# A change to a kernel

A Trainium2 kernel in Tile for eight cores. Each change is traced through the code before it is run; then its result is given, and at the end why.

## The inputs

From the reference program:

~~~python
D_MODEL = 1024
BATCH = 1
SEQ = 1024
DEPTH = 1
HEAD_DIM = 64
A_HEADS = 8
A_KV = 2
A_REP = A_HEADS // A_KV
A_WINDOW = 128
A_BLOCK = 128
B_HEADS = 8
B_KV = 2
B_REP = B_HEADS // B_KV
CMP_LEN = 32
CMP_STRIDE = 16
CMP_HIDDEN = 256
SEL_BLOCK = 64
SEL_TOPN = 16
SEL_Q_CHUNK = 64
B_WINDOW = 512
B_WIN_BLOCK = 128
N_BUCKETS = 32
MAX_EXACT = 16
MAX_DIST = 128
TOTAL_HEADS = A_HEADS + B_HEADS
N_GROUPS = 4
EXPERTS_PER_GROUP = 8
N_EXPERTS = N_GROUPS * EXPERTS_PER_GROUP
TOP_K_IN_GROUP = 2
EXPERT_FF = 512
MOE_BLOCK = 128
RMS_EPS = 1e-5
NEG = -1e30
FORCE = 1e9
A_QW = A_HEADS * HEAD_DIM
A_KVW = A_KV * HEAD_DIM
B_QW = B_HEADS * HEAD_DIM
B_KVW = B_KV * HEAD_DIM
IN_SIZES = (A_QW, A_KVW, A_KVW, B_QW, B_KVW, B_KVW, B_KVW, B_KVW, B_KVW, B_KVW, 3 * B_HEADS, 2 * D_MODEL)
IN_COLS = sum(IN_SIZES)
kernel_name = "hybrid_swa_sink_nsa_hier_moe"
_drawn_inputs = setup_float32
def setup_float32(seed: int = 0) -> dict:
    key = jax.random.key(0)
    keys = iter(jax.random.split(key, 24))
    nrm = lambda shape, scale: jax.random.normal(next(keys), shape, jnp.float32) * scale
    L = DEPTH
    return {
        "x": nrm((BATCH, SEQ, D_MODEL), 1.0),
        "rel_bias": nrm((N_BUCKETS, TOTAL_HEADS), 0.5),
        "norm_mix": 1.0 + nrm((L, D_MODEL), 0.1),
        "w_in": nrm((L, D_MODEL, IN_COLS), D_MODEL ** -0.5),
        "a_sinks": nrm((L, A_HEADS), 0.5),
        "cmp_pos_k": nrm((L, CMP_LEN, HEAD_DIM), 0.5),
        "cmp_w1_k": nrm((L, CMP_LEN * HEAD_DIM, CMP_HIDDEN), (CMP_LEN * HEAD_DIM) ** -0.5),
        "cmp_w2_k": nrm((L, CMP_HIDDEN, HEAD_DIM), CMP_HIDDEN ** -0.5),
        "cmp_pos_v": nrm((L, CMP_LEN, HEAD_DIM), 0.5),
        "cmp_w1_v": nrm((L, CMP_LEN * HEAD_DIM, CMP_HIDDEN), (CMP_LEN * HEAD_DIM) ** -0.5),
        "cmp_w2_v": nrm((L, CMP_HIDDEN, HEAD_DIM), CMP_HIDDEN ** -0.5),
        "w_br_a": nrm((L, A_QW, D_MODEL), A_QW ** -0.5),
        "w_br_b": nrm((L, B_QW, D_MODEL), B_QW ** -0.5),
        "w_out": nrm((L, D_MODEL, D_MODEL), D_MODEL ** -0.5),
        "norm_ffn": 1.0 + nrm((L, D_MODEL), 0.1),
        "w_group": nrm((L, D_MODEL, N_GROUPS), D_MODEL ** -0.5),
        "b_group": nrm((L, N_GROUPS), 0.01),
        "w_expert": nrm((L, D_MODEL, N_EXPERTS), D_MODEL ** -0.5),
        "b_expert": nrm((L, N_EXPERTS), 0.01),
        "w1": nrm((L, N_EXPERTS, D_MODEL, EXPERT_FF), D_MODEL ** -0.5),
        "w3": nrm((L, N_EXPERTS, D_MODEL, EXPERT_FF), D_MODEL ** -0.5),
        "w2": nrm((L, N_EXPERTS, EXPERT_FF, D_MODEL), EXPERT_FF ** -0.5),
        "norm_final": 1.0 + nrm((D_MODEL,), 0.1),
    }
def setup_float32(seed=0):
    import zlib
    import numpy as np
    out = dict(_drawn_inputs(seed))
    spreads = {}
    factors = {'a_sinks': 6.97, 'b_group': 3.968, 'b_expert': 4.384}
    for name, (base, spread) in spreads.items():
        noise = np.random.default_rng([zlib.crc32(name.encode()), seed]).standard_normal(out[name].shape)
        drawn = base * np.exp(spread * noise) if base else spread * noise
        out[name] = __import__('jax').numpy.asarray(drawn.astype(out[name].dtype))
    for name, factor in factors.items():
        out[name] = (out[name] * factor).astype(out[name].dtype)
    return out
def setup_inputs():
    return {k: jnp.asarray(v).astype(jnp.bfloat16) for k, v in setup_float32(0).items()}
~~~

## The kernel

This version passes the check below. Parts that the changes do not touch are left out, as marked.

~~~python
import math
import ml_dtypes
import numpy as np
import concourse.bass as bass
from concourse import mybir
from concourse.libnrt import PhysicalAddress, get_dma_mask_from_physical, logical_to_physical_core_id
BF = mybir.dt.bfloat16
F32 = mybir.dt.float32
I32 = mybir.dt.int32
U32 = mybir.dt.uint32
ALU = mybir.AluOpType
ACTF = mybir.ActivationFunctionType
AX = mybir.AxisListType
GROUPS = [list(range(8))]
NEG = -1e30
EPS = 1e-5
S = 1024
D = 1024
P = 128
DBG = False
CAP = 128
LOW = 104
def input_shard_spec():
    ax = ("core_a", "core_b", "hbm")
    return {
        "w1": (None, ax, None, None),
        "w3": (None, ax, None, None),
        "w2": (None, ax, None, None),
    }
def _bf(a):
    return np.ascontiguousarray(np.asarray(a, np.float32).astype(ml_dtypes.bfloat16))
def _bucket(n):
    n = np.maximum(n, 0)
    nf = np.maximum(n, 1).astype(np.float32)
    large = 16 + (np.log(nf / np.float32(16)) / np.float32(math.log(8.0)) * 16).astype(np.int32)
    large = np.minimum(large, 31)
    return np.where(n < 16, n, large)
def _constants():
# ... lines 39 to 42 left out
    n = np.arange(384) - 127
    oh = np.zeros((33, 2, 384), np.float32)
    for which, lim in ((0, 128), (1, 10**6)):
        ok = (n >= 0) & (n < lim)
        oh[_bucket(n)[ok], which, np.arange(384)[ok]] = 1.0
        oh[32, which, ~ok] = NEG
    full = np.concatenate([oh, oh[:, :, ::-1]], axis=1)
    c["dist"] = _bf(full.reshape(33, 4 * 384))
    k = np.arange(128)[:, None]
# ... lines 52 to 61 left out
    c["iota"] = np.tile(np.arange(128, dtype=np.float32), (128, 1))
    c["iotab"] = _bf(np.tile(np.arange(128), (128, 1)))
# ... lines 64 to 70 left out
def kernel(tc, ins, outs):
    nc = tc.nc
    V, A, G, T, Y = nc.vector, nc.scalar, nc.gpsimd, nc.tensor, nc.sync
# ... lines 74 to 79 left out
    def dump(name, ap):
        if DBG:
            t = nc.dram_tensor("dbg_" + name, list(ap.shape), ap.dtype)
            Y.dma_start(out=t.ap() if hasattr(t, "ap") and callable(t.ap) else t[:], in_=ap)
    def bcast_row(src_row, n):
        return src_row.partition_broadcast(P)
    from contextlib import ExitStack
    with ExitStack() as top:
# ... lines 88 to 99 left out
        E = mybir.EngineType
# ... lines 101 to 105 left out
        zt = hold.tile([P, D], BF, name="zt")
        V.memset(zt[:], 0.0)
        xts = [xp.tile([P, D], BF, name="xt", bufs=8) for _ in range(8)]
        def load_x(i):
            Y.dma_start(out=xts[i][:], in_=x[0, i * P:(i + 1) * P, :])
        ident = hold.tile([P, P], BF, name="ident")
        relh = cp.tile([33, 2], BF, name="relh")
        V.memset(relh[:], 1.0)
        distoh = cp.tile([33, 768], BF, name="distoh")
        wKV = ap_.tile([P, 8, 128], BF, name="wKV")
        wQ = ap_.tile([P, 8, 128], BF, name="wQ")
        wG = ap_.tile([P, 8, 3], BF, name="wG")
        gnorm = cp.tile([8, P], BF, name="gnorm")
        gcolf = cp.tile([P, 8], F32, name="gcolf")
        g8col = cp.tile([P, 8], F32, name="g8col")
        mhalf = hold.tile([P, 8], F32, name="mhalf")
        V.memset(mhalf[:], -0.5)
        mhalf2 = cp.tile([P, 1], F32, name="mhalf2")
        onesm = hold.tile([P, P], BF, name="onesm")
        V.memset(onesm[:], 1.0)
        wrb = hold.tile([P, 8, 40], BF, name="wrb")
        V.memset(wrb[:], 0.0)
        rb_b = hold.tile([P, 40], BF, name="rb_b")
        V.memset(rb_b[:], NEG)
        def wcols(w, c0, col, n):
            Y.dma_start(out=w[:, :, c0:c0 + n], in_=w_in[0, :, bass.ds(col, n)].rearrange("(k p) c -> p k c", p=P))
        load_x(0)
        Y.dma_start(out=ident[:], in_=cd["ident"][:, :])
        load_x(1)
        Y.dma_start(out=gnorm[:], in_=ins["norm_mix"][0, :].rearrange("(k p) -> k p", p=P))
# ... lines 136 to 143 left out
        Y.dma_start(out=distoh[:], in_=cd["dist"][:, 768:1536])
        load_x(4)
        identf = hold.tile([P, P], F32, name="identf")
        Y.dma_start(out=identf[:], in_=cd["identf"][:, :])
        for i in range(5, 8):
            load_x(i)
        br = cp.tile([2, 2, 384], BF, name="br")
        scr = nc.dram_tensor("bias_rows", [2, 384], BF)
# ... lines 152 to 155 left out
        ccol_b = cp.tile([P, 1], BF, name="ccol_b")
        sink_b = cp.tile([P, 1], BF, name="sink_b")
        Y.dma_start(out=ccol_b[:], in_=ins["rel_bias"][31, bass.ds(pid + 8, 1)].partition_broadcast(P))
        Y.dma_start(out=sink_b[:], in_=ins["a_sinks"][0, bass.ds(pid, 1)].partition_broadcast(P))
        flip = cp.tile([P, P], BF, name="flip")
        m4 = cp.tile([P, P], BF, name="m4")
        posn = cp.tile([32, 128], BF, name="posn")
        cw2k = cp.tile([P, 2, 64], BF, name="cw2k")
        cw2v = cp.tile([P, 2, 64], BF, name="cw2v")
        mc = cp.tile([P, 512], BF, name="mc")
        Y.dma_start(out=flip[:], in_=cd["flip"][:, :])
        Y.dma_start(out=m4[:], in_=cd["m4"][:, :])
        Y.dma_start(out=posn[:, 0:64], in_=ins["cmp_pos_k"][0])
        Y.dma_start(out=posn[:, 64:128], in_=ins["cmp_pos_v"][0])
        Y.dma_start(out=cw2k[:], in_=ins["cmp_w2_k"][0].rearrange("(m p) d -> p m d", p=P))
        Y.dma_start(out=cw2v[:], in_=ins["cmp_w2_v"][0].rearrange("(m p) d -> p m d", p=P))
        Y.dma_start(out=mc[:], in_=cd["mc"][:, :])
        xres = hp.tile([P, D], BF, name="xres")
        gffn = hold.tile([P, D], BF, name="gffn")
        gfull = hp.tile([P, D], BF, name="gfull")
        pair = hold.tile([P, P], F32, name="pair")
        epsf = hold.tile([P, 1], F32, name="epsf")
        gfin = hold.tile([P, 512], BF, name="gfin")
        iota = hold.tile([P, P], F32, name="iota")
        iotab = hold.tile([P, P], BF, name="iotab")
        tri = hold.tile([P, P], BF, name="tri")
        tok = hold.tile([P, 8, 4, 5], BF, name="tok")
        slotc = hold.tile([P, 2], F32, name="slotc")
        gfc = hp.tile([P, 8], BF, name="gfc")
# ... lines 185 to 199 left out
        wmg = ap_.tile([P, 8, 256], BF, name="wmg")
        dgs = ap_.tile([P, 8, P], F32, name="dgs", tag="big1")
        part0 = nc.dram_tensor("moe_part0", [S + P, 512], BF)
        part1 = nc.dram_tensor("moe_part1", [S + P, 512], BF)
        hn_all = nc.dram_tensor("hn_all", [S, D], BF)
        w1s, w3s, w2s = {}, {}, {}
        nbank = [0]
        def bank(shape, dt):
            nbank[0] += 1
            if nbank[0] % 2:
                return psT.tile(shape, dt, name="st", tag="st")
            return psO.tile(shape, dt, name="ot", tag="ot")
        pw = psS.tile([P, 1024], F32, name="sp")
        def warm(n):
            for _ in range(n):
                T.matmul(pw[:, 0:512], lhsT=zt[:, 0:P], rhs=zt[:, 0:512], start=True, stop=True)
        xT = ap_.tile([P, 8, S], BF, name="xT", tag="big0")
        ss = ap_.tile([P, 8], F32, name="ss")
        rstd = ap_.tile([P, 8], F32, name="rstd")
        hrstd = ap_.tile([P, 8], F32, name="hrstd")
        rrow = ap_.tile([P, S], F32, name="rrow")
        rps = [psS.tile([P, 1024], F32, name="sp")]
        onesf = cp.tile([P, P], F32, name="onesf")
        V.memset(onesf[:], 1.0)
        junk2 = hold.tile([P, D], BF, name="junk2")
        junk3 = gffn
        def square(i):
            A.activation(out=junk2[:], in_=xts[i][:], func=ACTF.Square, scale=1.0 / 32.0, accum_out=ss[:, i:i + 1])
        def square_v(i):
            V.scalar_tensor_tensor(out=junk3[:], in0=xts[i][:], scalar=1.0 / 1024.0, in1=xts[i][:], op0=ALU.mult, op1=ALU.mult, accum_out=ss[:, i:i + 1])
        def root(i, n):
            V.tensor_scalar(out=rstd[:, i:i + n], in0=ss[:, i:i + n], scalar1=EPS, scalar2=None, op0=ALU.add)
            G.tensor_tensor(out=rstd[:, i:i + n], in0=rstd[:, i:i + n], in1=mhalf[:, 0:n], op=ALU.pow)
        def spread(i, eng):
            dg = dgs[:, i, :]
            eng.tensor_scalar(out=dg, in0=identf[:], scalar1=rstd[:, i:i + 1], scalar2=None, op0=ALU.mult)
            T.matmul(rps[i // 4][:, i % 4 * P:(i % 4 + 1) * P], lhsT=onesf[:], rhs=dg, start=True, stop=True)
        tps = {}
        def turn(i):
            tps[i] = bank([P, 8, P], BF)
            for k in range(8):
                T.transpose(out=tps[i][:, k, :], in_=xts[i][:, k * P:(k + 1) * P], identity=ident[:])
        def keep(i, eng):
            (A.copy if eng is A else V.tensor_copy)(out=xT[:, :, i * P:(i + 1) * P], in_=tps[i][:])
        qA = ap_.tile([P, S], BF, name="qA")
        qB = ap_.tile([P, S], BF, name="qB")
        kA = ap_.tile([P, S], BF, name="kA")
        kS = ap_.tile([P, S], BF, name="kS")
        kW = ap_.tile([P, S], BF, name="kW")
        kcm = ap_.tile([64, 64], BF, name="kcm")
        vcm = ap_.tile([P, P], BF, name="vcm")
        V.memset(vcm[:], 0.0)
        vA = ap_.tile([P, 8, 64], BF, name="vA")
        vS = ap_.tile([P, 8, 64], BF, name="vS")
        vW = ap_.tile([P, 8, 64], BF, name="vW")
        gate = ap_.tile([P, 8, 3], F32, name="gate")
        kck = ap_.tile([P, S + 32], BF, name="kck")
        kcv = ap_.tile([P, S + 32], BF, name="kcv")
        pay = ap_.tile([P, 1024], BF, name="pay")
        recv = wp.tile([P, 8, 1024], BF, name="recv", tag="late")
        ccol = cp.tile([P, 1], F32, name="ccol")
        sinkc = cp.tile([P, 1], F32, name="sinkc")
        nsink = cp.tile([P, 1], F32, name="nsink")
        btile = cp.tile([P, 2, 256], BF, name="btile")
        hid = ap_.tile([P, 4, 64], BF, name="hid")
        V.memset(hid[:, :, 63:64], 0.0)
        def gain(w, c0, c1):
            G.tensor_tensor(out=w[:, :, c0:c1], in0=w[:, :, c0:c1], in1=(g8col if w is wQ else gcolf)[:].unsqueeze(2).to_broadcast([P, 8, c1 - c0]), op=ALU.mult)
        def project(h, w, pp=None, ks=range(8)):
            pp = bank([P, 512], F32) if pp is None else pp
            for k in ks:
                T.matmul(pp[:], lhsT=w[:, k, :], rhs=xT[:, k, h * 512:(h + 1) * 512], start=(k == 0), stop=(k == 7))
            return pp
        def keep_rows(dst, pp, lo, n, h):
            V.tensor_tensor(out=dst, in0=pp[lo:lo + n, :], in1=rrow[lo:lo + n, h * 512:(h + 1) * 512], op=ALU.mult)
        def project_t(h, w, m):
            pv = bank([P, 512], F32)
            for i in range(4):
                for k in range(8):
                    T.matmul(pv[:, i * m:i * m + m], lhsT=xT[:, k, (4 * h + i) * P:(4 * h + i + 1) * P], rhs=w[:, k, :], start=(k == 0), stop=(k == 7))
            return pv[:, 0:4 * m].rearrange("p (i c) -> p i c", c=m)
        def keep_t(dst, pv, h, m):
            V.tensor_tensor(out=dst, in0=pv, in1=rstd[:, 4 * h:4 * h + 4].unsqueeze(2).to_broadcast([P, 4, m]), op=ALU.mult)
# ... lines 283 to 338 left out
        Y.dma_start(out=wmg[:], in_=w_in[0, :, bass.ds(pid * 256 + 2072, 256)].rearrange("(k p) c -> p k c", p=P))
# ... lines 340 to 349 left out
        def release(dst, src):
            G.tensor_copy(out=dst, in_=src)
        cw1 = ap_.tile([P, 2, 16, 256], BF, name="cw1", tag="big1")
        release(cw1[0:1, 0, 0, 0:1], pay[0:1, 0:1])
        release(cw1[0:1, 1, 0, 0:1], pay[0:1, 0:1])
        Y.dma_start(out=cw1[:, 0], in_=ins["cmp_w1_k"][0].rearrange("(l p) h -> p l h", p=P))
        Y.dma_start(out=cw1[:, 1], in_=ins["cmp_w1_v"][0].rearrange("(l p) h -> p l h", p=P))
# ... lines 357 to 376 left out
        mgs = hp.tile([P, 8, 256], BF, name="mgs", tag="mgs")
        tg = hp.tile([P, 2048], BF, name="tg")
        def merge_gate(c):
            pg = bank([P, 512], F32)
            for ii in range(2):
                for k in range(8):
                    T.matmul(pg[:, ii * 256:(ii + 1) * 256], lhsT=xT[:, k, (2 * c + ii) * P:(2 * c + ii + 1) * P], rhs=wmg[:, k, :], start=(k == 0), stop=(k == 7))
            for ii in range(2):
                A.activation(out=mgs[:, 2 * c + ii, :], in_=pg[:, ii * 256:(ii + 1) * 256], func=ACTF.Tanh, scale=hrstd[:, 2 * c + ii:2 * c + ii + 1])
# ... lines 386 to 389 left out
        for e in range(3):
            w1s[e] = wp.tile([P, 8, 512], BF, name=f"w1_{e}")
            w3s[e] = wp.tile([P, 8, 512], BF, name=f"w3_{e}")
        def load_w(e, which, src):
            t = (w1s, w2s, w3s)[which - 1][e]
            release(t[0:1, 0, 0:1], src)
            Y.dma_start(out=t[:, :, :], in_=ins[f"w{which}"][0, e].rearrange("(k p) f -> p k f", p=P))
        def load_f(e, f, src):
            release(w2s[e][0:1, f, 0:1], src)
            Y.dma_start(out=w2s[e][:, f, :], in_=ins["w2"][0, e, f * P:(f + 1) * P, :])
# ... lines 400 to 403 left out
        def slot(kd):
            return bass.ds(grp * 4 + kd, 1)
        def turn_values(kd, v):
            pt = psT.tile([P, 8, 64], BF, name="st", tag="st")
            for i in range(8):
                T.transpose(out=pt[:, i, :], in_=recv[0:64, slot(kd), i * P:(i + 1) * P], identity=ident[0:64, 0:64])
            V.tensor_copy(out=v[:], in_=pt[:])
# ... lines 411 to 418 left out
        w2p = wp.tile([P, 2, 4, D], BF, name="w2p", tag="late")
        w2s[0], w2s[1] = w2p[:, 0], w2p[:, 1]
        osend = hp.tile([P, 8, P], BF, name="osend")
        orecv = hp.tile([P, 2, 8, 64], BF, name="orecv")
        den = ap_.tile([P, 8, 3], F32, name="den")
        neg = ap_.tile([P, 8, 3], F32, name="neg")
        denA = ap_.tile([P, 8], F32, name="denA")
        negA = ap_.tile([P, 8], F32, name="negA")
        es_a = ap_.tile([P, 8], F32, name="es_a")
        def near(sp, c, n, i, q, k, hh):
            b0 = i + 1 - n // P
            T.matmul(sp[:, c:c + n], lhsT=flip[:], rhs=btile[:, hh, 256 - n:256], start=True, stop=False)
            T.matmul(sp[:, c:c + n], lhsT=q[0:64, i * P:(i + 1) * P], rhs=k[0:64, b0 * P:b0 * P + n], start=False, stop=True)
        oA = psO.tile([P, 8, 64], F32, name="ot", tag="ot")
        def a_scores(g):
            sp = psS.tile([P, 1024], F32, name="sp")
            for ii in range(4):
                i = 4 * g + ii
                if i:
                    near(sp, ii * 256, 256, i, qA, kA, 0)
                else:
                    near(sp, 0, 128, 0, qA, kA, 0)
                    near(sp, 128, 128, 0, qA, kA, 0)
# ... lines 442 to 444 left out
            pr = pTp.tile([P, 1024], BF, name="prc", bufs=2)
            for ii in range(4):
                i = 4 * g + ii
                c0 = ii * 256 + (0 if i else 128)
                A.activation(out=pr[:, c0:ii * 256 + 256], in_=sp[:, c0:ii * 256 + 256], func=ACTF.Exp, bias=negA[:, i:i + 1], accum_out=denA[:, i:i + 1])
            return pr
        def a_turn(g, pr):
            pt = psT.tile([P, 8, P], BF, name="st", tag="st")
            lo = 0 if g else 1
            for b in range(lo, 8):
                T.transpose(out=pt[:, b, :], in_=pr[:, b * P:(b + 1) * P], identity=ident[:])
            pT = pTp.tile([P, 8, P], BF, name="pT", bufs=3)
            V.tensor_copy(out=pT[:, lo:8], in_=pt[:, lo:8])
            return pT
        def a_values(g, pT):
            for ii in range(4):
                i = 4 * g + ii
                if i:
                    T.matmul(oA[:, i, :], lhsT=pT[:, 2 * ii, :], rhs=vA[:, i - 1, :], start=True, stop=False)
                T.matmul(oA[:, i, :], lhsT=pT[:, 2 * ii + 1, :], rhs=vA[:, i, :], start=(i == 0), stop=True)
        def a_end():
            A.activation(out=es_a[:], in_=negA[:], func=ACTF.Exp, bias=sinkc[:])
            V.tensor_tensor(out=denA[:], in0=denA[:], in1=es_a[:], op=ALU.add)
            V.reciprocal(out=denA[:], in_=denA[:])
            V.tensor_tensor(out=osend[:, :, 0:64], in0=oA[:], in1=denA[:].unsqueeze(2).to_broadcast([P, 8, 64]), op=ALU.mult)
        xh = ap_.tile([P, 4, 63], F32, name="xh")
        x2 = ap_.tile([P, 4, 63], F32, name="x2")
        bcol = ap_.tile([P, 4], F32, name="bcol")
        phs = {}
        def compress(kv):
            t = kcv if kv else kck
            ph = phs[kv] = psT.tile([P, 2, 65], F32, name="st", tag="st")
            for m in range(2):
                for l in range(16):
                    T.matmul(ph[:, m, :], lhsT=cw1[:, kv, l, m * 128:(m + 1) * 128], rhs=t[:, 2 * l:2 * l + 1025:16],
                             start=(l == 0), stop=(l == 15), skip_group_check=True)
            c = slice(2 * kv, 2 * kv + 2)
            V.tensor_copy(out=bcol[:, c], in_=ph[:, :, 64])
            V.tensor_tensor(out=xh[:, c, :], in0=ph[:, :, 0:63], in1=bcol[:, c].unsqueeze(2).to_broadcast([P, 2, 63]), op=ALU.add)
        def gelu2():
            V.tensor_tensor(out=x2[:], in0=xh[:], in1=xh[:], op=ALU.mult)
            V.tensor_scalar(out=x2[:], in0=x2[:], scalar1=0.044715, scalar2=1.0, op0=ALU.mult, op1=ALU.add)
            V.tensor_tensor(out=x2[:], in0=x2[:], in1=xh[:], op=ALU.mult)
            A.activation(out=x2[:], in_=x2[:], func=ACTF.Tanh, scale=math.sqrt(2.0 / math.pi))
        def gelu2_end():
            V.scalar_tensor_tensor(out=hid[:, :, 0:63], in0=x2[:], scalar=1.0, in1=xh[:], op0=ALU.add, op1=ALU.mult)
            pk = psT.tile([P, 512], F32, name="st", tag="st")
            for m in range(2):
                T.matmul(pk[0:64, 0:64], lhsT=cw2k[:, m, :], rhs=hid[:, m, :], start=(m == 0), stop=(m == 1))
            for m in range(2):
                T.matmul(pk[0:64, 64:128], lhsT=hid[:, 2 + m, :], rhs=cw2v[:, m, :], start=(m == 0), stop=(m == 1))
            V.tensor_scalar(out=kcm[:], in0=pk[0:64, 0:64], scalar1=0.5, scalar2=None, op0=ALU.mult)
            for half in range(2):
                A.activation(out=vcm[half * 64:half * 64 + 64, half * 64:half * 64 + 64], in_=pk[0:64, 64:128], func=ACTF.Copy, scale=0.5)
        pcT = ap_.tile([P, 4, P], BF, name="pcT")
        sc = ap_.tile([P, 8, 64], F32, name="sc")
        pcs = ap_.tile([P, 8, 64], BF, name="pcs")
        def compressed_scores():
            sp = psS.tile([P, 1024], F32, name="sp")
            T.matmul(sp[:, 0:512], lhsT=ident[:], rhs=mc[:], start=True, stop=False, skip_group_check=True)
            for i in range(8):
                T.matmul(sp[:, i * 64:(i + 1) * 64], lhsT=qB[0:64, i * P:(i + 1) * P], rhs=kcm[:], start=False, stop=(i == 7), skip_group_check=True)
            s3 = sp[:, 0:512].rearrange("p (i n) -> p i n", n=64)
            V.tensor_reduce(out=neg[:, :, 0], in_=s3, axis=AX.X, op=ALU.max, negate=True)
            V.tensor_scalar(out=neg[:, :, 0], in0=neg[:, :, 0], scalar1=1e20, scalar2=None, op0=ALU.min)
            V.tensor_tensor(out=sc[:], in0=s3, in1=neg[:, :, 0:1].to_broadcast([P, 8, 64]), op=ALU.add)
            A.activation(out=pcs[:], in_=sc[:], func=ACTF.Exp)
        def compressed_turn():
            V.tensor_reduce(out=den[:, :, 0], in_=pcs[:], axis=AX.X, op=ALU.add)
            V.tensor_scalar(out=den[:, :, 0], in0=den[:, :, 0], scalar1=1e-30, scalar2=None, op0=ALU.max)
            pt = psT.tile([P, 4, P], BF, name="st", tag="st")
            for c in range(4):
                T.transpose(out=pt[:, c, :], in_=pcs[:, 2 * c:2 * c + 2, :].rearrange("p i n -> p (i n)"), identity=ident[:])
            A.copy(out=pcT[:], in_=pt[:])
        def score_mm(i, k, wb, edge):
            jlo = max(0, i - wb)
            sp = psS.tile([P, 1024], F32, name="sp")
            n = 256 if i >= 1 else 128
            b0 = max(0, i - 1)
            qi = slice(i * P, (i + 1) * P)
# ... lines 525 to 527 left out
            while j < i - 1:
                take = min(i - 1 - j, 2 if col == 256 else 4)
                ed = edge and j == i - 4
                T.matmul(sp[:, col:col + take * P], lhsT=qB[0:96, qi], rhs=k[0:96, j * P:(j + take) * P], start=True, stop=not ed)
# ... lines 532 to 537 left out
        def score_exp(i, spc, bi):
            sp, col, blocks = spc
            ng = neg[:, i, bi:bi + 1]
            V.tensor_reduce(out=ng, in_=sp[:, 0:col], axis=AX.X, op=ALU.max, negate=True)
            pr = pTp.tile([P, 1024 if bi == 1 else 640], BF, name="prc" if bi == 1 else "pr", bufs=2)
            A.activation(out=pr[:, 0:col], in_=sp[:, 0:col], func=ACTF.Exp, bias=ng, accum_out=den[:, i, bi:bi + 1])
            return pr, blocks
        def turn_probs(pr, blocks):
            pt = psT.tile([P, 8, P], BF, name="st", tag="st")
            for b in range(len(blocks)):
                T.transpose(out=pt[:, b, :], in_=pr[:, b * P:(b + 1) * P], identity=ident[:])
            return pt
        def keep_probs(pt, blocks, eng):
            pT = pTp.tile([P, 8, P], BF, name="pT", bufs=3)
            (A.copy if eng is A else V.tensor_copy)(out=pT[:, 0:len(blocks)], in_=pt[:, 0:len(blocks)])
            return pT
        def values(o, pT, blocks, v):
            for n, j in enumerate(blocks):
                T.matmul(o, lhsT=pT[:, n, :], rhs=v[:, j, :], start=(n == 0), stop=(n == len(blocks) - 1))
        obs = {}
        def b_mid(pi):
            T.matmul(obs[pi][:, :, 0, :], lhsT=pcT[:, pi, :], rhs=vcm[:].rearrange("p (a d) -> p a d", a=2), start=True, stop=True)
        def b_end(pi):
            i = 2 * pi
            r = ap_.tile([P, 2, 3], F32, name="rg", bufs=2)
            V.reciprocal(out=r[:], in_=den[:, i:i + 2, :])
            V.tensor_tensor(out=r[:], in0=r[:], in1=gate[:, i:i + 2, :], op=ALU.mult)
            ac = ap_.tile([P, 2, 3, 64], F32, name="ac", bufs=2)
            V.tensor_tensor(out=ac[:], in0=obs[pi][:], in1=r[:].unsqueeze(3).to_broadcast([P, 2, 3, 64]), op=ALU.mult)
            eng = V if pi == 3 else G
            eng.tensor_tensor(out=ac[:, :, 0, :], in0=ac[:, :, 0, :], in1=ac[:, :, 1, :], op=ALU.add)
            eng.tensor_tensor(out=osend[:, i:i + 2, 64:128], in0=ac[:, :, 0, :], in1=ac[:, :, 2, :], op=ALU.add)
# ... lines 570 to 578 left out
        gelu2()
        load_w(0, 1, xh[0:1, 0, 0:1])
        a_values(0, p0)
        p1 = a_turn(1, p1)
        merge_gate(3)
        a_values(1, p1)
        wbr = ap_.tile([P, 8, D], BF, name="wbr", tag="big0")
        wout = ap_.tile([P, 8, D], BF, name="wout", tag="big1")
        steps = [lambda s_: load_w(0, 3, s_), lambda s_: load_m(wbr, 0, "w_br_a", 0, s_), lambda s_: load_m(wbr, 4, "w_br_b", 0, s_),
                 lambda s_: load_m(wout, 0, "w_out", 0, s_), lambda s_: load_m(wout, 4, "w_out", 512, s_),
                 lambda s_: load_w(1, 1, s_), lambda s_: load_w(1, 3, s_), lambda s_: None]
        def load_m(t, k0, nm, r0, src):
            release(t[0:1, k0, 0:1], src)
            Y.dma_start(out=t[:, k0:k0 + 4, :], in_=ins[nm][0, r0:r0 + 512].rearrange("(k p) c -> p k c", p=P))
        def idle(dst, n):
            dst = dst.rearrange("p a b c -> p (a b c)")
            for _ in range(n):
                T.matmul(dst, lhsT=zt[:, 0:P], rhs=zt[:, 0:dst.shape[1]], start=True, stop=True)
        ps_ = pw_ = late = None
        for i in range(10):
# ... lines 599 to 621 left out
            if 0 < i < 9:
                tW = turn_probs(*pw_)
                kW_ = keep_probs(tW, pw_[1], A if i in (4, 5, 6, 7) else V)
                late = (i - 1, kW_, pw_[1])
            if i < 8:
# ... lines 627 to 633 left out
            if 0 < i < 9:
                pi = (i - 1) // 2
                if i % 2:
                    obs[pi] = psO.tile([P, 2, 3, 64], F32, name="ot", tag="ot")
# ... lines 638 to 655 left out
        pw = psT.tile([P, 512], F32, name="st", tag="st")
        for _ in range(11):
            T.matmul(pw[:], lhsT=ident[:], rhs=osend[:, 0:4, :].rearrange("p a b -> p (a b)"), start=True, stop=True)
        for which, e in ((1, 2), (3, 2)):
            load_w(e, which, orecv[0:1, 0, 0, 0:1])
        load_w(0, 2, orecv[0:1, 0, 0, 0:1])
        oT = hp.tile([P, 2, 4, P], BF, name="oT")
        for ab in range(2):
            pt = bank([P, 4, P], BF)
            for c in range(4):
                T.transpose(out=pt[:, c, :], in_=orecv[:, ab, 2 * c:2 * c + 2, :].rearrange("p r f -> p (r f)"), identity=ident[:])
            (A.copy if ab else V.tensor_copy)(out=oT[:, ab], in_=pt[:])
        merT = hp.tile([P, 8, P], BF, name="merT")
        yab = [psS.tile([P, 2, 512], F32, name="sp") for _ in range(2)]
# ... lines 670 to 674 left out
        wr = hold.tile([P, 8, 40], F32, name="wr")
        rbias = hold.tile([P, 40], F32, name="rbias")
        G.tensor_tensor(out=wr[:], in0=wrb[:], in1=gfc[:].unsqueeze(2).to_broadcast([P, 8, 40]), op=ALU.mult)
        G.tensor_copy(out=rbias[:], in_=rb_b[:])
        wall = hold.tile([P, 8, 2, 32], F32, name="wall")
        xch = top.enter_context(ExitStack())
        cc = xch.enter_context(tc.collective(replica_groups=GROUPS, shared_outs=[hn_all[:, :], wall[:]], sems=3, stream="hn"))
        cc.wait_entry_barrier(synchronizes=[wall[:]])
        for c in range(2):
            gab = hp.tile([P, 2, 512], BF, name="gab", bufs=2)
            for ab in range(2):
                V.scalar_tensor_tensor(out=gab[:, ab, :], in0=tg[:, ab * 1024 + c * 512:ab * 1024 + (c + 1) * 512], scalar=1.0, in1=yab[c][:, ab, :], op0=ALU.add, op1=ALU.mult)
            pt = bank([P, 4, P], F32)
            for k in range(4):
                for ab in range(2):
                    T.matmul(pt[:, k, :], lhsT=gab[:, ab, k * P:(k + 1) * P], rhs=ident[:], start=(ab == 0), stop=(ab == 1))
            A.copy(out=merT[:, c * 4:c * 4 + 4, :], in_=pt[:])
        hres = hold.tile([P, D], F32, name="hres")
        hg = hp.tile([P, D], F32, name="hg", tag="tg")
        st2 = hold.tile([P, 8], F32, name="st2")
        hnT = hp.tile([P, 8, P], F32, name="hnT", tag="mgs")
        hnb = hold.tile([P, D], BF, name="hnb")
        lg = hold.tile([P, 40], F32, name="lg")
        mos = []
        for c in range(2):
            cs = slice(c * 512, (c + 1) * 512)
            mo = bank([P, 512], F32)
            for k in range(8):
                T.matmul(mo[:], lhsT=merT[:, k, :], rhs=wout[:, k, cs], start=(k == 0), stop=(k == 7))
            mos.append(mo)
        halves = [slice(0, 512), slice(512, 1024)]
        def residual(c):
            V.scalar_tensor_tensor(out=hres[:, halves[c]], in0=mos[c][:], scalar=0.5, in1=xres[:, halves[c]], op0=ALU.mult, op1=ALU.add)
            A.activation(out=junk2[:, halves[c]], in_=hres[:, halves[c]], func=ACTF.Square, scale=1.0 / 32.0, accum_out=st2[:, c:c + 1])
        def turn_hidden(c, engs):
            for h, eng in enumerate(engs):
                pt = bank([P, 2, P], F32)
                for k in range(2):
                    kk = 4 * c + 2 * h + k
                    T.transpose(out=pt[:, k, :], in_=hres[:, kk * P:(kk + 1) * P], identity=identf[:])
                (A.copy if eng is A else V.tensor_copy)(out=hnT[:, 4 * c + 2 * h:4 * c + 2 * h + 2, :], in_=pt[:])
        def with_gain(c):
            V.tensor_tensor(out=hg[:, halves[c]], in0=hres[:, halves[c]], in1=gffn[:, halves[c]], op=ALU.mult)
        residual(0)
        with_gain(0)
        turn_hidden(0, (A, A))
        residual(1)
        turn_hidden(1, (V, A))
        V.scalar_tensor_tensor(out=st2[:, 2:3], in0=st2[:, 0:1], scalar=EPS, in1=st2[:, 1:2], op0=ALU.add, op1=ALU.add)
        G.tensor_tensor(out=st2[:, 2:3], in0=st2[:, 2:3], in1=mhalf[:, 0:1], op=ALU.pow)
        with_gain(1)
        V.tensor_scalar(out=hnb[:, 0:512], in0=hg[:, 0:512], scalar1=st2[:, 2:3], scalar2=None, op0=ALU.mult)
        A.activation(out=hnb[:, 512:1024], in_=hg[:, 512:1024], func=ACTF.Copy, scale=st2[:, 2:3])
        hparts = [slice(0, 512), slice(512, 1024)]
        def send_rows(c):
            return cc.remote_dma_broadcast_einops(hn_all[:, hparts[c]], hnb[:, hparts[c]], remote_sem=cc.sems[c], repeat="R p f -> S (R p) f")
        hinc = [send_rows(0)]
        pl = bank([P, 512], F32)
        for k in range(8):
            T.matmul(pl[:, 0:40], lhsT=hnT[:, k, :], rhs=wr[:, k, :], start=(k == 0), stop=(k == 7))
        V.scalar_tensor_tensor(out=lg[:], in0=pl[:, 0:40], scalar=st2[:, 2:3], in1=rbias[:], op0=ALU.mult, op1=ALU.add)
        es1.close()
        mp = top.enter_context(tc.sbuf_pool(name="moe", bufs=1, reuse_waits="tile"))
        ps = top.enter_context(tc.psum_pool(name="ps_m", bufs=1))
        hfold = mp.tile([P, 2, 2, 256], F32, name="hfold")
        fin = mp.tile([P, 2, 8, 512], BF, name="fin")
        finz = fin[:].rearrange("p a b c -> p (a b c)")
        def clear(i):
            A.copy(out=finz[:, i * 1024:(i + 1) * 1024], in_=zt[:])
        for e in range(2, 4):
            w2s[e] = mp.tile([P, 4, D], BF, name=f"w2_{e}")
        w1s[3] = mp.tile([P, 8, 512], BF, name="w1_3")
        w3s[3] = mp.tile([P, 8, 512], BF, name="w3_3")
        g8 = mp.tile([P, 8], F32, name="g8")
        gi8 = mp.tile([P, 8], U32, name="gi8")
        gif = mp.tile([P, 1], F32, name="gif")
        rs = mp.tile([P, 8], F32, name="rs")
        ge = mp.tile([P, 4], F32, name="ge")
        V.max(out=g8[:], in_=lg[:, 0:8])
        V.max_index(out=gi8[:], in_max=g8[:], in_values=lg[:, 0:8])
        V.tensor_copy(out=gif[:], in_=gi8[:, 0:1])
        V.tensor_scalar(out=rs[:, 0:1], in0=g8[:, 0:1], scalar1=-1.0, scalar2=None, op0=ALU.mult)
        A.activation(out=ge[:], in_=lg[:, 0:4], func=ACTF.Exp, bias=rs[:, 0:1], accum_out=rs[:, 1:2])
        gm = mp.tile([P, 4], F32, name="gm")
        V.tensor_scalar(out=gm[:], in0=iota[:, 0:4], scalar1=gif[:], scalar2=NEG, op0=ALU.not_equal, op1=ALU.mult)
        em = mp.tile([P, 32], F32, name="em")
        V.tensor_tensor(out=em[:].rearrange("p (g e) -> p g e", e=8), in0=lg[:, 8:40].rearrange("p (g e) -> p g e", e=8),
                        in1=gm[:].unsqueeze(2).to_broadcast([P, 4, 8]), op=ALU.add)
        e8 = mp.tile([P, 8], F32, name="e8")
        ei8 = mp.tile([P, 8], U32, name="ei8")
        eif = mp.tile([P, 2], F32, name="eif")
        V.max(out=e8[:], in_=em[:])
        V.max_index(out=ei8[:], in_max=e8[:], in_values=em[:])
        V.tensor_copy(out=eif[:], in_=ei8[:, 0:2])
        V.tensor_tensor(out=rs[:, 2:3], in0=e8[:, 1:2], in1=e8[:, 0:1], op=ALU.subtract)
        A.activation(out=rs[:, 3:4], in_=rs[:, 2:3], func=ACTF.Exp)
        wmine = mp.tile([P, 2, 32], F32, name="wmine")
        w2nd = mp.tile([P, 2, 32], F32, name="w2nd")
        w1st = mp.tile([P, 32], F32, name="w1st")
        V.tensor_scalar(out=w1st[:], in0=iota[:, 0:32], scalar1=eif[:, 0:1], scalar2=None, op0=ALU.is_equal)
        V.tensor_scalar(out=w2nd[:, 1, :], in0=iota[:, 0:32], scalar1=eif[:, 1:2], scalar2=None, op0=ALU.is_equal)
        V.scalar_tensor_tensor(out=rs[:, 4:5], in0=rs[:, 3:4], scalar=1.0, in1=rs[:, 1:2], op0=ALU.add, op1=ALU.mult)
        V.tensor_tensor(out=wmine[:, 1, :], in0=w1st[:], in1=w2nd[:, 1, :], op=ALU.add)
        V.reciprocal(out=rs[:, 5:6], in_=rs[:, 4:5])
        V.tensor_scalar(out=w2nd[:, 0, :], in0=w2nd[:, 1, :], scalar1=rs[:, 3:4], scalar2=None, op0=ALU.mult)
        V.tensor_tensor(out=w2nd[:, 0, :], in0=w2nd[:, 0, :], in1=w1st[:], op=ALU.add)
        V.tensor_scalar(out=wmine[:, 0, :], in0=w2nd[:, 0, :], scalar1=rs[:, 5:6], scalar2=None, op0=ALU.mult)
        for i in range(3):
            clear(i)
        dump("wmine", wmine[:].rearrange("p a b -> p (a b)"))
        inc = cc.remote_dma_broadcast_einops(wall[:], wmine[:], remote_sem=cc.sems[2], repeat="R p a f -> S p R a f")
        hinc.append(send_rows(1))
        for f in range(3):
            load_f(1, f, wmine[0:1, 0, 0:1])
        cc.wait_inc(cc.sems[2], inc, acquire=[wall[:]])
        for c in range(2):
            cc.wait_inc(cc.sems[c], hinc[c], acquire=[hn_all[:, hparts[c]]])
        xch.close()
        mkb = mp.tile([P, 8, 4], BF, name="mkb")
        mkn = mp.tile([P, 8, 4], F32, name="mkn")
        own = bass.ds(pid * 4, 4)
        V.tensor_copy(out=mkb[:], in_=wall[:, :, 1, own])
        pc = ps.tile([P, 512], F32, name="pb", bufs=2)
        T.matmul(pc[:, 0:32], lhsT=tri[:], rhs=mkb[:].rearrange("p t e -> p (t e)"), start=True, stop=False, skip_group_check=True)
        for t in range(7):
            T.matmul(pc[:, 4 * t + 4:32].rearrange("p (t e) -> p t e", e=4), lhsT=onesm[:],
                     rhs=mkb[:, t:t + 1, :].to_broadcast([P, 7 - t, 4]), start=False, stop=(t == 6), skip_group_check=True)
        V.tensor_scalar(out=mkn[:], in0=wall[:, :, 1, own], scalar1=1.0, scalar2=1e6, op0=ALU.subtract, op1=ALU.mult)
        G.tensor_copy(out=tok[:, :, :, 3], in_=wall[:, :, 0, own])
        G.tensor_tensor(out=tok[:, :, :, 4], in0=wall[:, :, 0, own], in1=tok[:, :, :, 3], op=ALU.subtract)
        pos = mp.tile([P, 8, 4], F32, name="pos")
        posb = mp.tile([P, 8, 4], BF, name="posb")
        pcs_ = mp.tile([P, 8, 4], F32, name="pcs_")
        V.tensor_tensor(out=posb[:].rearrange("p t e -> p (t e)"), in0=pc[:, 0:32], in1=mkn[:].rearrange("p t e -> p (t e)"), op=ALU.add)
        A.copy(out=pcs_[:].rearrange("p t e -> p (t e)"), in_=pc[:, 0:32])
        mka = mp.tile([P, 8, 32], BF, name="mka")
        A.copy(out=mka[:], in_=wall[:, :, 1, :])
        for i in range(3, 8):
            clear(i)
        G.tensor_tensor(out=pos[:], in0=pcs_[:], in1=mkn[:], op=ALU.add)
        parts = (part0, part1)
        nri = mp.tile([P, 1], I32, name="nri")
        xgs = [mp.tile([CAP, D], BF, name=f"xg{e}") for e in range(4)]
        ixs = [mp.tile([CAP, 5], F32, name=f"ix{e}") for e in range(4)]
        gis = [mp.tile([CAP, 1], I32, name=f"gi{e}") for e in range(4)]
        sis = [mp.tile([CAP, 1], I32, name=f"si{e}") for e in range(4)]
        wss = [mp.tile([CAP, 1], F32, name=f"ws{e}") for e in range(4)]
        xgTs = [mp.tile([P, 8, CAP], BF, name=f"xgT{c}") for c in range(2)]
        def turn_rows(e, n):
            xgT = xgTs[e % 2]
            for h in range(2):
                pt = ps.tile([P, 4, P], BF, name="pb", bufs=2)
                for k in range(4):
                    T.transpose(out=pt[:, k, 0:n], in_=xgs[e][0:n, (4 * h + k) * P:(4 * h + k + 1) * P], identity=ident[0:n, 0:n])
                (A.copy if h else V.tensor_copy)(out=xgT[:, 4 * h:4 * h + 4, 0:n], in_=pt[:, :, 0:n])
        def spin(k):
            pz = ps.tile([P, 512], F32, name="p1", bufs=1)
            for _ in range(k):
                T.matmul(pz[:, 0:128], lhsT=zt[:, 0:P], rhs=zt[:, 0:128], start=True, stop=True)
        def dispatch(first=False):
            if not first:
                V.tensor_scalar(out=pos[:], in0=pos[:], scalar1=float(CAP), scalar2=None, op0=ALU.subtract)
                V.tensor_copy(out=posb[:], in_=pos[:])
            ohs = {}
            def one_hot(e, h):
                if not h:
                    ohs[e] = mp.tile([P, 8, CAP], BF, name="oh", bufs=3)
                ts = slice(4 * h, 4 * h + 4)
                V.tensor_tensor(out=ohs[e][:, ts], in0=iotab[:, 0:CAP].unsqueeze(1).to_broadcast([P, 4, CAP]), in1=posb[:, ts, e:e + 1].to_broadcast([P, 4, CAP]), op=ALU.is_equal)
            def fetch(e):
                pi = ps.tile([P, 512], F32, name="py", bufs=2) if e == 3 else ps.tile([P, 512], F32, name="pb", bufs=2)
                for t in range(8):
                    T.matmul(pi[0:CAP, 0:5], lhsT=ohs[e][:, t, :], rhs=tok[:, t, e, :], start=(t == 0), stop=(t == 7))
                ix, gi = ixs[e], gis[e]
                V.tensor_copy(out=ix[:], in_=pi[0:CAP, 0:5])
                V.tensor_tensor(out=gi[:], in0=ix[:, 0:1], in1=ix[:, 1:2], op=ALU.add)
                G.indirect_dma_start(out=xgs[e][:], out_offset=None, in_=hn_all[:, :], in_offset=bass.IndirectOffsetOnAxis(ap=gi[:], axis=0))
            one_hot(0, 0)
            if first:
                spin(10)
            one_hot(0, 1)
            for e in range(3):
                if e < 2:
                    one_hot(e + 1, 0)
                fetch(e)
                if first:
                    if e == 0:
                        load_f(1, 3, gis[e][0:1, 0:1])
                    load_f(2, e, gis[e][0:1, 0:1])
                    if e == 2:
                        load_f(2, 3, gis[e][0:1, 0:1])
                if first and e == 0:
                    pn = ps.tile([P, 512], F32, name="py", bufs=2)
                    for t in range(8):
                        T.matmul(pn[:, 0:32], lhsT=onesm[:], rhs=mka[:, t, :], start=(t == 0), stop=(t == 7))
                if first:
                    spin((12, 14, 7)[e])
                if e < 2:
                    one_hot(e + 1, 1)
                if first and e == 0:
                    cmax = mp.tile([P, 1], F32, name="cmax")
                    V.tensor_reduce(out=cmax[:], in_=pn[:, 0:32], axis=AX.X, op=ALU.max)
                if first and e == 1:
                    V.tensor_copy(out=nri[:], in_=cmax[:])
            turn_rows(0, CAP)
            if first:
                load_w(3, 1, gis[2][0:1, 0:1])
                load_w(3, 3, gis[2][0:1, 0:1])
                load_w(3, 2, gis[2][0:1, 0:1])
                for h in range(2):
                    for b in range(2):
                        Y.dma_start(out=hfold[64 * b:64 * b + 64, h], in_=hres[64 * h:64 * h + 64, :].rearrange("p (a b d) -> p b a d", a=2, b=2)[:, b])
            def last():
                one_hot(3, 0)
                one_hot(3, 1)
                fetch(3)
            return last
        def mlp(n, last):
            hTs = {}
            def second(e):
                for c in range(2):
                    y = mp.tile([CAP, 512], BF, name="y", bufs=8)
                    for q in ((slice(0, 256), slice(256, 512)) if e == 3 else (slice(0, 512),)):
                        py = ps.tile([P, 512], F32, name="pb" if e == 3 and q.start else "py", bufs=2)
                        for f in range(4):
                            T.matmul(py[0:n, q], lhsT=hTs[e][f], rhs=w2s[e][:, f, c * 512 + q.start:c * 512 + q.stop], start=(f == 0), stop=(f == 3))
                        if q.start if e == 3 else c:
                            V.tensor_scalar(out=y[0:n, q], in0=py[0:n, q], scalar1=wss[e][0:n], scalar2=None, op0=ALU.mult)
                        else:
                            A.activation(out=y[0:n, q], in_=py[0:n, q], func=ACTF.Copy, scale=wss[e][0:n])
                    G.indirect_dma_start(out=parts[c][:, :], out_offset=bass.IndirectOffsetOnAxis(ap=sis[e][0:n], axis=0), in_=y[0:n], in_offset=None,
                                         compute_op=ALU.add)
            def first_layer(w, pp, e, fs=range(4)):
                for f in fs:
                    for k in range(8):
                        T.matmul(pp[:, f * n:(f + 1) * n], lhsT=w[:, k, f * P:(f + 1) * P], rhs=xgTs[e % 2][:, k, 0:n],
                                 start=(k == 0), stop=(k == 7))
            def slots(e):
                sf = mp.tile([CAP, 1], F32, name="sf", bufs=4)
                si, ws = sis[e], wss[e]
                V.scalar_tensor_tensor(out=sf[:], in0=ixs[e][:, 2:3], scalar=slotc[0:CAP, 1:2], in1=gis[e][:], op0=ALU.mult, op1=ALU.add)
                V.tensor_scalar(out=si[:], in0=sf[:], scalar1=slotc[0:CAP, 0:1], scalar2=None, op0=ALU.add)
                V.tensor_tensor(out=ws[:], in0=ixs[e][:, 3:4], in1=ixs[e][:, 4:5], op=ALU.add)
            for e in range(3):
                slots(e)
            for e in range(4):
                p1 = ps.tile([P, 512], F32, name="p1", bufs=1)
                first_layer(w1s[e], p1, e)
                if e == 0:
                    last()
                    slots(3)
                th = mp.tile([P, 4 * CAP], F32, name="th", bufs=2)
                A.activation(out=th[:, 0:4 * n], in_=p1[:, 0:4 * n], func=ACTF.Tanh, scale=0.5)
                V.scalar_tensor_tensor(out=th[:, 0:4 * n], in0=th[:, 0:4 * n], scalar=1.0, in1=p1[:, 0:4 * n], op0=ALU.add, op1=ALU.mult)
                if e:
                    second(e - 1)
                if e < 3:
                    turn_rows(e + 1, n)
                hTs[e] = []
                for fs in ((range(0, 2), range(2, 4)) if e == 3 else (range(4),)):
                    p3 = ps.tile([P, 512], F32, name="p1" if fs.start else "p3", bufs=1)
                    first_layer(w3s[e], p3, e, fs)
                    hT = mp.tile([P, 4 * CAP], BF, name="hT", bufs=3)
                    cols = slice(fs.start * n, fs.stop * n)
                    V.scalar_tensor_tensor(out=hT[:, cols], in0=th[:, cols], scalar=0.5, in1=p3[:, cols], op0=ALU.mult, op1=ALU.mult)
                    hTs[e] += [hT[:, f * n:(f + 1) * n] for f in fs]
            second(3)
        last = dispatch(True)
        cnt = nc.values_load(nri[0:1, 0:1], min_val=0, max_val=1024)
        with tc.If(cnt <= LOW) as fits:
            mlp(LOW, last)
        with fits.Else():
            with tc.If(cnt <= CAP) as fits2:
                mlp(CAP, last)
            with fits2.Else():
                mlp(CAP, last)
                with tc.For_i(CAP, cnt, CAP):
                    mlp(CAP, dispatch())
        pes = [[ps.tile([P, 512], F32, name=nm, bufs=2) for _ in range(2)] for nm in ("pe", "py")]
        for h in range(2):
            for c in range(2):
                T.matmul(pes[h][c][:, 0:256], lhsT=identf[:], rhs=hfold[:, h, c, :], start=True, stop=False)
        warm = ps.tile([P, 512], F32, name="p1", bufs=1)
        for _ in range(5):
            T.matmul(warm[:], lhsT=zt[:, 0:P], rhs=zt[:, 0:512], start=True, stop=True)
        every = mp.tile([P, 2, 2, 8, 256], BF, name="every")
        with tc.collective(replica_groups=GROUPS, shared_outs=[every[:]], sems=4, stream="rs") as cc:
            for h in range(2):
                for a in range(2):
                    dst = every[:, h, a]
                    src = parts[a][0:S, :].rearrange("(s h p) (b d) -> h s b p d", h=2, p=64, b=2)[h]
                    inc = cc.remote_dma_broadcast_einops(dst, src, remote_sem=cc.sems[2 * h + a], rearrange="R S b p d -> S (b p) R d")
                    cc.wait_inc(cc.sems[2 * h + a], inc, acquire=[dst])
        hg2 = mp.tile([P, 2, 256], F32, name="hg2")
        ob = [mp.tile([P, 512], BF, name=f"ob{h}") for h in range(2)]
        sqs = [mp.tile([P, 4], F32, name=f"sq{h}") for h in range(2)]
        pms = [ps.tile([P, 512], F32, name="pb", bufs=2) for _ in range(2)]
        A.activation(out=sqs[0][:, 3:4], in_=epsf[:], func=ACTF.Sqrt)
        def add_up(h, c):
            for r in range(8):
                T.matmul(pes[h][c][:, 0:256], lhsT=ident[:], rhs=every[:, h, c, r, :], start=False, stop=(r == 7))
            A.activation(out=junk2[:, (2 * h + c) * 256:(2 * h + c) * 256 + 256], in_=pes[h][c][:, 0:256], func=ACTF.Square, scale=1.0 / 32.0, accum_out=sqs[h][:, c:c + 1])
            if not c:
                V.tensor_tensor(out=hg2[:, h, :], in0=pes[h][0][:, 0:256], in1=gfin[:, 0:256], op=ALU.mult)
        def norm(h):
            sq = sqs[h]
            for c in range(2):
                T.matmul(pms[h][:, 0:1], lhsT=pair[:], rhs=sq[:, c:c + 1], start=(c == 0), stop=(c == 1))
            A.activation(out=sq[:, 2:3], in_=pms[h][:, 0:1], func=ACTF.Sqrt, bias=epsf[:])
            V.reciprocal(out=sq[:, 3:4], in_=sq[:, 2:3])
            A.activation(out=ob[h][:, 0:256], in_=hg2[:, h, :], func=ACTF.Copy, scale=sq[:, 3:4])
            V.scalar_tensor_tensor(out=ob[h][:, 256:512], in0=pes[h][1][:, 0:256], scalar=sq[:, 3:4], in1=gfin[:, 256:512], op0=ALU.mult, op1=ALU.mult)
        add_up(0, 0)
        add_up(0, 1)
        norm(0)
        add_up(1, 0)
        add_up(1, 1)
        norm(1)
        with tc.collective(replica_groups=GROUPS, shared_outs=[fin[:]], sems=2, stream="fin") as cc:
            for arm in tc.SwitchCoreId([E.Pool], n=128):
                first = arm.logical - arm.logical % 8
                phys = [logical_to_physical_core_id(first + r, arm.node_id_4) for r in range(8)]
                me = arm.logical % 8
                if me:
                    pa = PhysicalAddress.from_phys(phys[0], node_id=arm.node_id_4)
                    for c in range(2):
                        cc.remote_dma(fin[:, c, me, :], ob[c][:], remote_sem=cc.sems[c], pid=pa.pnc, routing_id=pa.rid,
                                      dma_engine_mask=get_dma_mask_from_physical(phys[me], phys[0]))
                else:
                    got = sum(bin(get_dma_mask_from_physical(phys[r], phys[0])).count("1") for r in range(1, 8))
                    cc.wait_entry_barrier(synchronizes=[fin[:]])
# ... lines 1006 to 1008 left out
        def store(q, h, b, t, src):
            q.dma_start(out=ov[h, b][:, t], in_=src[b * 64:b * 64 + 64].rearrange("p t (a d) -> p t a d", a=2))
        for h in range(2):
            for b in range(2):
                store((G if b else A) if h else Y, h, b, slice(0, 1), ob[h][:].unsqueeze(1))
        for h in range(2):
            for a in range(2):
                for b in range(2):
                    (A if b else Y).dma_start(out=ov[h, b][:, 1:8, a], in_=fin[b * 64:b * 64 + 64, h, 1:8, a * 256:a * 256 + 256])
~~~

## The check

Each version is built for the chip and then run in the instruction-level simulator with its race detector on. The run must end, and the outputs must be finite and agree with the reference within bounds. A version can fail by a data race, a semaphore race, a deadlock, NaN or inf, wrong values, a read of memory that it has not written, or a refusal by the build. The simulator fills memory that was never written with NaN and refuses most reads of bytes that still belong to an earlier tile. Tile gives a tile its slot at its first write; tiles of one tag take their slots in the order in which the code first writes them, while other ready work may be reordered; a deadlock over slots is found when the kernel is built.

## Change 1, to the kernel above

~~~diff
--- before.py
+++ after.py
@@ -784,7 +784,7 @@
         dump("wmine", wmine[:].rearrange("p a b -> p (a b)"))
         inc = cc.remote_dma_broadcast_einops(wall[:], wmine[:], remote_sem=cc.sems[2], repeat="R p a f -> S p R a f")
         hinc.append(send_rows(1))
-        for f in range(3):
+        for f in range(2):
             load_f(1, f, wmine[0:1, 0, 0:1])
         cc.wait_inc(cc.sems[2], inc, acquire=[wall[:]])
         for c in range(2):
@@ -820,6 +820,7 @@
         sis = [mp.tile([CAP, 1], I32, name=f"si{e}") for e in range(4)]
         wss = [mp.tile([CAP, 1], F32, name=f"ws{e}") for e in range(4)]
         xgTs = [mp.tile([P, 8, CAP], BF, name=f"xgT{c}") for c in range(2)]
+        oh3 = mp.tile([P, 8, CAP], BF, name="oh3")
         def turn_rows(e, n):
             xgT = xgTs[e % 2]
             for h in range(2):
@@ -838,7 +839,7 @@
             ohs = {}
             def one_hot(e, h):
                 if not h:
-                    ohs[e] = mp.tile([P, 8, CAP], BF, name="oh", bufs=3)
+                    ohs[e] = oh3 if e == 3 else mp.tile([P, 8, CAP], BF, name="oh", bufs=2)
                 ts = slice(4 * h, 4 * h + 4)
                 V.tensor_tensor(out=ohs[e][:, ts], in0=iotab[:, 0:CAP].unsqueeze(1).to_broadcast([P, 4, CAP]), in1=posb[:, ts, e:e + 1].to_broadcast([P, 4, CAP]), op=ALU.is_equal)
             def fetch(e):
@@ -854,11 +855,11 @@
                 spin(10)
             one_hot(0, 1)
             for e in range(3):
-                if e < 2:
-                    one_hot(e + 1, 0)
+                one_hot(e + 1, 0)
                 fetch(e)
                 if first:
                     if e == 0:
+                        load_f(1, 2, gis[e][0:1, 0:1])
                         load_f(1, 3, gis[e][0:1, 0:1])
                     load_f(2, e, gis[e][0:1, 0:1])
                     if e == 2:
@@ -869,25 +870,22 @@
                         T.matmul(pn[:, 0:32], lhsT=onesm[:], rhs=mka[:, t, :], start=(t == 0), stop=(t == 7))
                 if first:
                     spin((12, 14, 7)[e])
-                if e < 2:
-                    one_hot(e + 1, 1)
+                one_hot(e + 1, 1)
                 if first and e == 0:
                     cmax = mp.tile([P, 1], F32, name="cmax")
                     V.tensor_reduce(out=cmax[:], in_=pn[:, 0:32], axis=AX.X, op=ALU.max)
                 if first and e == 1:
                     V.tensor_copy(out=nri[:], in_=cmax[:])
             turn_rows(0, CAP)
-            if first:
-                load_w(3, 1, gis[2][0:1, 0:1])
-                load_w(3, 3, gis[2][0:1, 0:1])
-                load_w(3, 2, gis[2][0:1, 0:1])
-                for h in range(2):
-                    for b in range(2):
-                        Y.dma_start(out=hfold[64 * b:64 * b + 64, h], in_=hres[64 * h:64 * h + 64, :].rearrange("p (a b d) -> p b a d", a=2, b=2)[:, b])
             def last():
-                one_hot(3, 0)
-                one_hot(3, 1)
                 fetch(3)
+                if first:
+                    load_w(3, 1, gis[3][0:1, 0:1])
+                    load_w(3, 3, gis[3][0:1, 0:1])
+                    load_w(3, 2, gis[3][0:1, 0:1])
+                    for h in range(2):
+                        for b in range(2):
+                            Y.dma_start(out=hfold[64 * b:64 * b + 64, h], in_=hres[64 * h:64 * h + 64, :].rearrange("p (a b d) -> p b a d", a=2, b=2)[:, b])
             return last
         def mlp(n, last):
             hTs = {}
~~~

### Trace

1. The hunks in order.
- `for f in range(2)`: row f=2 of `w2s[1]` is no longer loaded at the `wmine` point.
- New tile `oh3`, [P, 8, CAP] BF in `mp`, with its own tag.
- `one_hot`: expert 3 uses `oh3`; tag `oh` goes from 3 slots to 2.
- Loop in `dispatch`: `one_hot(e + 1, 0)` and `one_hot(e + 1, 1)` run for e=0..2, so expert 3's one-hot is built outside `last`; `load_f(1, 2, ...)` is added at e=0.
- After `turn_rows(0, CAP)`: three `load_w(3, ...)` and four `hfold` DMAs leave `dispatch` and enter `last()` under `if first`, now sourced from `gis[3]`.

2. `w2s[1]` rows. `w2s[1]` is `w2p[:, 1]`. Rows 0 and 1 load from `wmine`; rows 2 and 3 from `load_f(1, 2, gis[0]...)` and `load_f(1, 3, gis[0]...)`. The only reader is `second(1)`, `rhs=w2s[e][:, f, ...]`, called in `mlp` at e=2, after `dispatch(True)` in every arm. All four rows are written before that read. The release is a GpSimd copy of one I32 element in SBUF to one BF element, and its source is written by `V.tensor_tensor(out=gi[:], ...)` in `fetch(0)`, called just above. Both operands are in SBUF, legal for GpSimd. The row is whole.

3. Space. One `oh` slot is 8*128*2 = 2048 bytes per partition. Three slots were 6144; two plus `oh3` are again 6144. The total does not grow. No PSUM tag is added: `fetch(3)` still takes `py`, the others `pb`.

4. Do two `oh` slots for three tiles close a cycle? First trip by hand. Vector: `one_hot(0,0)` and `one_hot(0,1)` fill slot 0. At e=0, `one_hot(1,0)` takes slot 1; `fetch(0)` runs eight matmuls on `ohs[0]`, then Vector writes `ix` and `gi`; `one_hot(1,1)` follows. At e=1, `one_hot(2,0)` needs slot 0, so it waits for the matmuls of `fetch(0)`. Those need only `ohs[0]`, `tok` and a `pb` bank. `ohs[0]` is complete before, and `tok` columns 3 and 4 come from GpSimd copies of `wall`. None waits on `one_hot(2,0)`. At e=2, `one_hot(3,0)` writes `oh3`, which waits for no `oh` slot, then `fetch(2)`, then `one_hot(3,1)`. TensorE order: fetch(0), pn, spin, fetch(1), spin, fetch(2), spin, turns; every wait points backwards.

5. The `pb` banks. `pc` is the first, `pi` of e=0 the second, `pi` of e=1 takes `pc`'s bank after `posb` and `pcs_` are read, and `pi` of e=2 takes e=0's after `V.tensor_copy(out=ix[:], in_=pi[0:CAP, 0:5])`. That copy precedes `one_hot(2,0)` in Vector order, so the added slot wait cannot hold it back. Still acyclic.

6. Is the expert 3 one-hot from the right `posb`? In the first dispatch `posb` comes from `pc` plus `mkn`; `pos` and `posb` are changed only under `if not first`. Building `oh3` before the branch gives the values `last` computed earlier. Both halves, ts 0:4 and 4:8, are written (h=0 and h=1 at e=2), and `fetch(3)` reads t=0..7. In the overflow arm, `mlp(CAP, last)` reads the first `oh3` before the loop starts. A middle trip calls `dispatch()`: pos minus 128, `posb` rewritten, `oh3` rewritten at e=2, then `fetch(3)` inside `mlp`. The loop's first write follows the read in `mlp(CAP, last)` by Tile's tracking of one named tile, and from one loop trip to the next the loop's back edge is a full barrier. `ohs` is created anew per call, so each closure finds its own `ohs[3]`. It closes.

7. What does `first` mean inside `last`? It is the parameter of the enclosing `dispatch`. The `last` from `dispatch(True)` emits the loads in all three arms where it is called: `mlp(LOW, last)`, `mlp(CAP, last)` under `fits2`, and `mlp(CAP, last)` in its Else. The one from `dispatch()` emits only `fetch(3)`. Thus exactly one load of expert 3's weights executes on any path; loop trips use those already resident.

8. Do the weights arrive before use? In `mlp` at e=0 come `first_layer(w1s[0], ...)` and then `last()`. `w1s[3]` and `w3s[3]` are first read at e=3, `w2s[3]` in `second(3)`. Every read stands after the DMA in the same arm, and Tile inserts the wait on its completion. `gis[3]` is written in `fetch(3)` one line above its use as `src`. The same I32 to BF copy is legal as in step 2.

9. First write inside a conditional: `w1s[3]`, `w3s[3]`, `w2s[3]` and `hfold` now get their slots in the first arm. Could another arm lack the address, or the reuse wait for memory of the closed pools? Each has its own name, hence one slot in a pool with `bufs=1`, so the address is the same in each arm. For old users: the arms are entered on `cnt`, loaded from `nri`, which depends on `pn`, `mka`, `wall`, hence on `lg` and `hres`. The printed uses of the merge tiles (`wout`, `merT`, `hnT`) feed those values, and `hg` feeds `hnb`, whose sends are awaited before `xch.close()`. An ordering chain is therefore present besides Tile's own waits. How Tile carries reuse waits into a second arm the Trainium skill does not say.

10. `hfold` is read after the conditional: `T.matmul(pes[h][c][:, 0:256], lhsT=identf[:], rhs=hfold[:, h, c, :], ...)`. Is it written on every path? Four DMAs cover h=0,1 and partitions 0:64 and 64:128, in each arm. The source `hres` lives in `hold`, still open, last written by `residual(1)`, so the delay reads the same data. The matmul must wait on a sync-queue DMA issued inside an arm, where a different copy of the instruction runs per arm; Tile generates those waits across conditionals. `parts`, scattered into in the arms and read afterwards by the `rs` collective, needs such a join too, but on the GpSimd queue. The sync queue now has work in the arms; `values_load` is given no engine list, so whether it supplies that queue rests on its default.

11. Removed block: `turn_rows(0, CAP)` now ends `dispatch`. Nothing printed between there and the conditional reads `w1s[3]`, `w3s[3]`, `w2s[3]` or `hfold`. GpSimd neighbours in `last`: the indirect gather into `xgs[3]`, three one-element copies, later the scatters. The copies wait for `gis[3]`, which the gather needs as well, so no new direction of waiting appears.

12. Weighing. Space, slots, one-hot values and weight coverage hold on every path. The riskiest new access is the read of `hfold` after the conditional; it closes on the four DMAs in `last`, called in all three arms, with Tile's join ordering the read. Residual doubt lies in sync-queue DMAs and first writes inside arms. The left-out lines touch none of the moved operands as far as printed code shows. The forecast is a pass.

Verdict before the run: it passes the check (chance of passing: 77 in 100).

### Result

The version passed the check.

## Why change 1 passed

A near version deadlocked:

~~~text
concourse.bass_interp.DeadlockException: Deadlock detected!
Tile oh_3032 (needed by I-3018, BassTileLoopBlock from kernel.py::948) is waiting for a slot of tag 'oh' (without tag= or offset=, a tile's tag is its name) of pool 'moe' (bufs=3); only 1 of that tag's slots is held (by oh_1596), but this control-flow block can't start until as many are free as its body uses.
If the tiles on a line above must be live at the same time, raise bufs= for their tag or give some of them another tag.
Core 0 deadlocked waiting for tile slot oh_3032 (space=SB, bytes=262144, tag=Some("oh_moe_1393")) in instruction I-3018
~~~

From that version to this one:

~~~diff
--- before.py
+++ after.py
@@ -821,4 +821,5 @@
         wss = [mp.tile([CAP, 1], F32, name=f"ws{e}") for e in range(4)]
         xgTs = [mp.tile([P, 8, CAP], BF, name=f"xgT{c}") for c in range(2)]
+        oh3 = mp.tile([P, 8, CAP], BF, name="oh3")
         def turn_rows(e, n):
             xgT = xgTs[e % 2]
@@ -839,5 +840,5 @@
             def one_hot(e, h):
                 if not h:
-                    ohs[e] = mp.tile([P, 8, CAP], BF, name="oh", bufs=3)
+                    ohs[e] = oh3 if e == 3 else mp.tile([P, 8, CAP], BF, name="oh", bufs=2)
                 ts = slice(4 * h, 4 * h + 4)
                 V.tensor_tensor(out=ohs[e][:, ts], in0=iotab[:, 0:CAP].unsqueeze(1).to_broadcast([P, 4, CAP]), in1=posb[:, ts, e:e + 1].to_broadcast([P, 4, CAP]), op=ALU.is_equal)
~~~

The likeliest place to break was the slot accounting of tag `oh` around `tc.For_i(CAP, cnt, CAP)`. This change builds expert 3's one-hot in `dispatch(True)`, before the conditional, yet its last read is `fetch(3)` inside `last()`, called in all three arms. The tile therefore lives across the branch.

The near version took that tile from `oh` with `bufs=3`. Its message gives the rule: a control-flow block "can't start until as many are free as its body uses". In that version the loop body's `dispatch()` allocates four `oh` tiles, and the block did not start with two of the three slots free, so it needed all three. One was held by `oh_1596`. It is `ohs[3]` of the first dispatch: the other three are last read before the branch, and the repair, which leaves them in `oh` with one slot fewer and moves only expert 3's tile out, removes the deadlock. The message shows that it was still held when the loop block waited; that readers spanning the arms keep it held past `mlp(CAP, last)` is an inference about the builder.

The line that prevents this is `ohs[e] = oh3 if e == 3 else mp.tile([P, 8, CAP], BF, name="oh", bufs=2)`. Experts 0 to 2 are read by `fetch` before the conditional, so no `oh` slot needs to stay held. `oh3` is one tile rewritten in each trip and asks for no new slot. In the kernel before the change, `last()` built and read expert 3's one-hot inside the arm, so none crossed the branch.

On a chip. No chip run of this version is shown, and a pass in the simulator leaves that open.

The trace in hindsight. The forecast was right. Step 6 came nearest: it saw that `oh3` is "one named tile" rewritten in the loop. Step 4 worked the two `oh` slots only through the first dispatch; no step asked whether the loop block could start with a one-hot held across the branch, so the real risk was not closed.

Step 4 is false in one detail: "`tok` columns 3 and 4 come from GpSimd copies of `wall`". Only column 3 does; column 4 is a GpSimd `tensor_tensor` with `ALU.subtract`.

Step 9 is false where it says that the sends of `hnb` "are awaited before `xch.close()`". `cc.wait_inc` as called there only declares the count that will arrive and executes nothing; what waits is this core's later access to `hn_all`, first the gathers in `fetch`. Tile's own waits on the readers of `hg` are what protect its memory.

Step 1 is loose: only the three `load_w(3, ...)` calls take `gis[3]` as their release source, while the `hfold` DMAs still read `hres` and have no such source.

The pass settles, for the build and for the arm that the simulator ran, step 9's doubt on first writes inside arms and step 10's on sync-queue DMAs in the arms. Both had rested on unknown builder behaviour.

To carry over. When a tile's write is moved ahead of a conditional while its read stays inside the arms, count its tag's slots against every loop in those arms: a loop block whose body uses none of the tag's held tiles needs a free slot for each new tile of the tag that its body uses, up to all `bufs` slots, before it starts.
